# A change to a kernel

A Trainium2 kernel in raw Bass. Each change is traced through the code before it is run; then its result is given, and at the end why.

## The inputs

From the reference program:

~~~python
D_MODEL = 1024
BATCH = 1
SEQ = 256
DEPTH = 2
MIX_WIDTH = D_MODEL
SSD_HEADS = 8
SSD_HEAD_DIM = 64
SSD_INNER = SSD_HEADS * SSD_HEAD_DIM
SSD_GROUPS = 2
SSD_STATE = 128
SSD_CONV = 4
SSD_CHUNK = 256
SSD_XBC = SSD_INNER + 2 * SSD_GROUPS * SSD_STATE
SC_HEADS = 4
SC_HEAD_DIM = 64
SC_WIDTH = SC_HEADS * SC_HEAD_DIM
SC_CONV = 3
NSA_HEADS = 4
NSA_HEAD_DIM = 64
NSA_WIDTH = NSA_HEADS * NSA_HEAD_DIM
NSA_KV = NSA_HEAD_DIM
CMP_BLOCK = 32
CMP_STRIDE = 16
CMP_HIDDEN = 128
SEL_BLOCK = 64
SEL_TOPK = 16
SEL_LOCAL = 2
WINDOW = 512
Q_BLOCK = 128
ROPE_THETA = 10000.0
D_FF = 2752
FFN_CONV = 3
EPS = 1e-6
NEG = -1e30
FORCE = 1e9
IN_SIZES = (SSD_INNER, SSD_XBC, SSD_HEADS, SC_WIDTH, SC_WIDTH, SC_WIDTH, NSA_WIDTH,
            NSA_KV, NSA_KV, NSA_KV, NSA_KV, NSA_KV, NSA_KV, 3 * NSA_HEADS)
N_IN = sum(IN_SIZES)
GRID_W = 64
CTX_LEN = 256
N_MIXERS = 4
N_MOD = 9
D_FF_2 = 2816
ROPE_BASE = 10000.0
ROPE_DIM = 64
NEG_INF = -1e30
MLA_HEADS = 8
MLA_Q_RANK = 512
MLA_NOPE = 128
def setup_inputs(seed=0):
    out = dict(first_inputs(seed))
    for name, value in second_inputs(seed + 1).items():
        if name != "x":
            out[name + "_2"] = value
    return out
def setup_inputs(seed=0):
    import zlib
    import numpy as np
    out = dict(_drawn_inputs(seed))
    spreads = {}
    factors = {'ssd_d': 5.875,
     'ssd_norm_w': 3.509,
     'cmp_k_pos': 8.0,
     'cmp_v_pos': 8.0,
     'ffn_norm_w': 3.17,
     'ffn_conv_b': 3.16,
     'final_norm_w': 2.776,
     'mod_b_2': 2.872,
     'norm_g_2': 8.0,
     'final_norm_g_2': 2.802,
     'mla_q_norm_2': 8.0,
     'mla_kv_norm_2': 8.0,
     'swa_sink_2': 8.0}
    for name, (base, spread) in spreads.items():
        noise = np.random.default_rng([zlib.crc32(name.encode()), seed]).standard_normal(out[name].shape)
        drawn = base * np.exp(spread * noise) if base else spread * noise
        out[name] = jnp.asarray(drawn.astype(out[name].dtype))
    for name, factor in factors.items():
        out[name] = (out[name] * factor).astype(out[name].dtype)
    return out
~~~

## The kernel

This version passes the check below. Parts that the changes do not touch are left out, as marked.

~~~python
from contextlib import ExitStack
import concourse.bass as bass
import numpy as np
from concourse import mybir
F32 = mybir.dt.float32
F32R = mybir.dt.float32r
ALU = mybir.AluOpType
ACT = mybir.ActivationFunctionType
AXX = mybir.AxisListType.X
P = 128
DM = 1024
KD = DM // P
T = 256
EPS = 1e-6
NEG = -1e30
LAYERS = 2
HEADS, HDIM, GROUPS, STATE = 8, 64, 2, 128
# ... lines 18 to 23 left out
TM = HEADS + 64 + 64 + 12
U_KCVC, U_VCKC, U_KS, U_KW, U_Q, U_SCB, U_SCC, U_SCH, U_XBC, U_Z, U_TILES = 0, 1, 2, 3, 4, 6, 8, 10, 12, 20, 24
PAD = 3
UW = PAD + T
# ... lines 28 to 30 left out
RAW = 4
HALVES = 2
PANEL = 2048
# ... lines 34 to 50 left out
IN_ORDER = (0, 1, 3, 7, 8, 9, 10, 11, 12, 5, 6, 4)
IN_PANELS = len(IN_ORDER)
# ... lines 53 to 58 left out
SPLIT_AT = {}
# ... lines 60 to 65 left out
        SPLIT_AT[_at] = len(SPLIT_AT)
# ... lines 67 to 86 left out
FRONT = tuple(k * TM + T - TM for k in range(2, KD + 1, 2))
FRONT = tuple(zip((0,) + FRONT[:-1], FRONT))
FRONT_HALVES = ((0, FRONT[1][1]), (FRONT[1][1], FRONT[3][1]))
# ... lines 90 to 101 left out
def whole_norm(tiles, a=0, b=T):
# ... lines 103 to 107 left out
    out, at = {}, 0
# ... lines 109 to 112 left out
PARAMS, PARAM_W = table(
# ... lines 114 to 124 left out
        self.at = {}
    def take(self, name, n):
        base = self.at.get(name, 0)
        self.at[name] = base + n
        return base
# ... lines 130 to 152 left out
    at = KD * P if (name, n) == raws_of(name, 1)[-1] and name.endswith("_in") else 0
# ... lines 154 to 163 left out
def half_slot(name, n):
    return SPLIT_AT[name, n] % HALVES
def two_blocks(nc, xT, ctxT, params_d, consts_d, weights, out_d):
    ctx = ExitStack()
    with ctx:
        bytes_at = [nc.sbuf_base + 31 & ~31]
        def sb(name, shape, dt=F32, at=None):
            off = bytes_at[0] if at is None else at
            size = 4 * int(np.prod(shape[1:])) + 31 & ~31
            if at is None:
                bytes_at[0] += size
            assert off + size <= nc.sbuf_usable_end, name
            return nc.alloc_sbuf_tensor_at("sb_" + name, shape, dt, offset=off)
        sems = {}
        def S(name):
            if name not in sems:
                sems[name] = ctx.enter_context(nc.semaphore(name))
            return sems[name]
        raw = [sb(f"raw{s}", [P, PANEL]) for s in range(RAW)]
        w_hi = [sb(f"w_hi{s}", [P, PANEL], F32R) for s in range(HALVES)]
        w_lo = [sb(f"w_lo{s}", [P, PANEL], F32R) for s in range(HALVES)]
        res = sb("res", [P, KD, 2 * T])
        H = bytes_at[0]
        bytes_at[0] += 32768
        h_wide = [sb(f"h_{n}", [P, KD, 2 * T], F32R, at=H + 16384 * i) for i, n in enumerate(("hi", "lo"))]
        h_thin = [sb(f"hx_{n}", [P, KD, T], F32R, at=H + 8192 * i) for i, n in enumerate(("hi", "lo"))]
# ... lines 190 to 195 stand in the diff
        kvv = sb("kvv", [P, T], at=H + 28672)
        sct = sb("sct", [P, 2, T], at=H + 26624)
        M = bytes_at[0]
# ... lines 199 to 202 left out
        normed_f = sb("normed", [P, KD, 2 * T], at=M)
        first_squares = sb("first_squares", [P, KD, T], at=M + 16384)
        params = sb("params", [P, PARAM_W])
# ... lines 206 to 208 left out
        sq = sb("sq", [P, 2, 2 * T])
        sq_sum = sb("sq_sum", [P, 2 * T])
        eps = sb("eps", [P, 1])
        eps_squared = sb("eps_squared", [P, 1])
        first_gain = sb("first_gain", [P, KD])
# ... lines 214 to 219 stand in the diff
        sbS = sb("sbS", [P, 2, 512], at=A)
# ... lines 221 to 231 left out
        products = sb("products", [P, DM], at=A + 6144)
# ... lines 233 to 249 left out
        bank = [ctx.enter_context(nc.psum_tensor(f"bank{b}", [P, 512], F32)) for b in range(8)]
        def par(name, a=0, b=None):
            at, w = PARAMS[name]
            return params[:, at + a:at + (w if b is None else b)]
        def con(name, a=0, b=None):
            at, w = CONSTS[name]
            return consts[:, at + a:at + (w if b is None else b)]
# ... lines 257 to 261 left out
        U, at = region(0, U_TILES, UW)
        xc, at = region(at, 8, T)
        xdt, at = region(at, 2, INNER)
        yss = U[:, 0:4, PAD:UW]
        nsa_y = U[:, 4:6, PAD:UW]
        krq, at = region(at, 4, T)
        tm, at = region(at, 2, TM)
        acsT, at = region(at, T)
        nPCT, at = region(at, 2, P)
        lat_hi = sb("lat_hi", [P, 6, 512], F32R, at=M)
        lat_lo = [sb(f"lat_lo{i}", [P, 3, 512], F32R, at=H + 16384 * i + 10240) for i in range(2)]
        key_rope, at = region(6 * 512, 512)
# ... lines 274 to 284 left out
        sq_q, at = region(KD * 2 * T, 8, T)
        sq_qrot, at = region(at, 8, T)
        sq_k, at = region(at, SWA_KV, 512)
        sq_v, at = region(at, 4, T)
# ... lines 289 to 297 left out
        def h_of(N):
            return h_wide if N > T else h_thin
# ... lines 300 to 305 left out
        def mod(l, c, k, s):
            q = (l * N_MOD + c) * KD + k
            return modT[:, q, s:s + 1]
# ... lines 309 to 318 left out
        rstd_spread = bank[7][:, T:2 * T]
# ... lines 320 to 322 left out
        def in_bank(j):
            return bank[(j + 1) % 2 if j < 9 else 0]
# ... lines 325 to 332 left out
        def streams(n):
            return [(s, s * T) for s in range(n // T)]
        block = ctx.enter_context(nc.Block())
        @block.sync
        def _(sp):
            for q in (0, 2):
# ... lines 339 to 347 stand in the diff
                sp.wait_ge(S("raw_free"), k + 1)
                slot = raw_slot(name, n)
# ... lines 350 to 356 stand in the diff
            sp.wait_ge(S("stored"), 16 * (KD // 2))
# ... lines 358 to 374 left out
        def _(pe):
            tally = Tally()
            take = tally.take
            def mm(out, lhsT, rhs, start, stop):
                return nc.tensor.matmul(out, lhsT, rhs, start=start, stop=stop, skip_group_check=True)
            def mm3(out, w, x, start, stop):
                (wh, wl), (xh, xl) = w, x
                mm(out, wh, xh, start, False)
                mm(out, wh, xl, False, False)
                return mm(out, wl, xh, False, stop)
# ... lines 385 to 388 left out
            def panel(name, n):
                pe.wait_ge(S("raw_free"), RAW_AT[raws_of(name, n)[-1]] + 1 + RAW)
                slot = half_slot(name, n)
                return w_hi[slot], w_lo[slot]
# ... lines 393 to 405 left out
            def both(pair, *index):
                return tuple(x[index] for x in pair)
            def cols(w, a, n=P):
                return both(w, slice(None), slice(a, a + n))
# ... lines 410 to 422 left out
            def keep_clock(n):
                for _ in range(n):
                    mm(bank[1][:, 0:P], inv[512][:, :], inv[256][:, :], True, True)
            def sum_tokens(squares, start, stop):
                for b in range(2):
                    last = mm(token_sum(b), squares[:, b * P:(b + 1) * P], inv[1024][:, 0:4], start and b == 0, stop)
                return last
            def spread_rstd(i):
                pe.wait_ge(S("rstd_ready"), i + 1)
# ... lines 432 to 437 stand in the diff
                c = take("rms_done", 1)
                pe.wait_ge(S("rms_done"), c)
                pe.wait_ge(S("norm_sq"), b + KD - 1)
                pe.wait_ge(S("sq_added"), a + KD - 2)
# ... lines 442 to 474 left out
                def ready(k=K - 1):
                    pe.wait_ge(S("norm_split"), b + (k + 1) * per)
# ... lines 477 to 479 left out
                def ready(s, k=KD - 1):
                    pe.wait_ge(S("norm_split"), b + order.index(s) * KD + k + 1)
# ... lines 482 to 653 left out
            def mixers(l):
# ... lines 655 to 694 stand in the diff
                    o = in_bank(1)[:, t * T:(t + 1) * T]
# ... lines 696 to 699 left out
                    if t == 0:
                        panel(L + "_in", IN_ORDER[1])
# ... lines 702 to 716 stand in the diff
                            last.then_inc(S("panels_used"), 1)
                in_steps(32, 56)
                pe.wait_ge(S("consts_in"), 16)
                pe.wait_ge(S("in_evac"), e + 3)
# ... lines 721 to 895 left out
                last.then_inc(S("norm_sum"), 1)
                flips(3)
                pe.wait_ge(S("head_rstd_ready"), l + 1)
                for b in range(2):
                    last = mm(head_rstd[:, b * P:(b + 1) * P], rstd[:, b:b + 1].to_broadcast([P, P]), ident, True, True)
# ... lines 901 to 907 stand in the diff
                pe.wait_ge(S("nsa_out"), n0 + 4)
                for n in (2, 3):
                    ws[n] = panel(L + "_out", n)
                    if n == 3:
# ... lines 912 to 938 stand in the diff
# ... lines 939 to 1184 left out
        def _(act):
            take = Tally().take
            def run(out, in_, func, **kw):
                return nc.scalar.activation(out, in_, func, **kw)
            def panel_done(name, n):
                act.wait_ge(S("panels_used"), SPLIT_AT[name, n] + 1)
# ... lines 1191 to 1206 left out
                    def ahead():
                        if n < begun:
                            pass
                        elif n + 2 < count:
                            high(name, n + 2)
                        elif after and (n == count - 2 or not defer):
                            high(after, n + 2 - count)
# ... lines 1214 to 1222 left out
            def root_by_token(n):
                act.wait_ge(S("norm_sum"), n)
                sums = bank[7][:, 0:8].rearrange("p (b c) -> p b c", b=2)[:, :, 0]
                run(rstd[:, 0:2], sums, ACT.Sqrt, bias=eps[:, :]).then_inc(S("rms_done"), 1)
# ... lines 1227 to 1238 left out
            def second_high(i):
# ... lines 1240 to 1247 left out
                else:
                    if half == 0:
                        act.wait_ge(S(f"landed{raw_slot('l1_in', 2)}"), landed_value("l1_in", 2))
                    ks = slice(half * KD // 2, (half + 1) * KD // 2)
                    last = run(split_part("l1_in", 2, w_hi[s])[:, :, ks, :],
                               landed_part("l1_in", 2, raw[raw_slot("l1_in", 2)])[:, :, ks, :], ACT.Copy)
                    if half:
                        last.then_inc(S("high"), 1)
            def res_square(N, layers=False):
                run(root_warm[:, :], eps[:, :], ACT.Sqrt)
                b = take("res_done", KD)
# ... lines 1259 to 1273 stand in the diff
                a = take("sq_added", KD - 3)
                c = take("norm_sum", 2)
# ... lines 1276 to 1291 left out
            def enter(after, tools, shift, first=True, x_done=None, c_half=None):
# ... lines 1293 to 1324 left out
                for n in range(KD, 2 * KD):
# ... lines 1326 to 1367 stand in the diff
                def body(n, ahead):
# ... lines 1369 to 1509 left out
            def mixers(l):
                L = f"l{l}"
# ... lines 1512 to 1536 stand in the diff
                def silu_xbc(t):
                    act.wait_ge(S("xbc_conv"), x + t + 1)
                    run(xc[:, t, :], xc[:, t, :], ACT.Silu).then_inc(S("xbc_ready"), 1)
                def condition(i):
                    if l == 0:
                        rows = cond[:, :, :].rearrange("p s (q k) -> p s q k", k=KD)
                        act.wait_ge(S("cond_spread"), i + 1)
                        for j in range(4):
                            k, s = divmod(4 * i + j, 2)
# ... lines 1546 to 1553 stand in the diff
                        run(gate[:, :, :], tm[:, :, 136:148], ACT.Exp, scale=-1.0).then_inc(S("dt_exp"), 1)
                        run(ea[:, :], par(f"a_log{l}"), ACT.Exp).then_inc(S("dt_exp"), 1)
                act.wait_ge(S("raw_free"), RAW_AT[L + "_cmp", 1] + 1 + RAW)
                run(hid_parts[:, :], bank[6][:, 0:P], ACT.Copy).then_inc(S("hid_copied"), 1)
# ... lines 1558 to 1560 left out
# ... lines 1561 to 1573 stand in the diff
                evacuate(8)
# ... lines 1575 to 1577 left out
                def ssd_gap(t):
# ... lines 1579 to 1581 left out
                    for h2 in range(2):
                        hh, p, src = 2 * t + h2, decays[t % 2], bank[2 + 2 * (t % 2) + h2]
# ... lines 1584 to 1632 left out
# ... lines 1633 to 1639 stand in the diff
# ... lines 1640 to 1648 left out
# ... lines 1649 to 1655 stand in the diff
                copies(3)
                for i in range(2):
                    act.wait_ge(S("sc_ready"), 2 * l + i + 1)
                    run(h_thin[0][:, 4 + i, :], sct[:, i, :], ACT.Copy).then_inc(S("mix_high"), 1)
                high_y = take("ssd_scaled", 4)
                for k in range(4):
                    act.wait_ge(S("ssd_scaled"), high_y + k + 1)
                    run(h_thin[0][:, k, :], yss[:, k, :], ACT.Copy).then_inc(S("ssd_high"), 1)
                out(3)
# ... lines 1665 to 1680 stand in the diff
            ffn2_wide("m0a", "mla_down", (0, 3))
# ... lines 1682 to 1830 left out
        def _(dve):
# ... lines 1832 to 1834 left out
            def panel_done(name, n):
                dve.wait_ge(S("panels_used"), SPLIT_AT[name, n] + 1)
# ... lines 1837 to 1843 left out
            def front_low(name, i):
                if i == 0 and name == "l0_in":
                    dve.wait_ge(S("front_high"), 2)
                else:
                    dve.wait_ge(S("high"), SPLIT_AT[name, 0] + 1)
                if i:
                    dve.wait_ge(S("raw_free"), RAW_AT[name, 0] + RAW)
                s, at = half_slot(name, 0), slice(*FRONT_HALVES[i])
                V.tensor_tensor(w_lo[s][:, at], raw[raw_slot(name, 0)][:, at], w_hi[s][:, at].bitcast(F32),
                                ALU.subtract).then_inc(S("raw_free" if i else "front_low"), 1)
# ... lines 1854 to 1889 left out
                    def ahead():
                        if n + 2 < count:
                            low(name, n + 2)
                        elif after == "l1_in":
                            front_low(after, n + 2 - count)
                        elif after and (n == count - 2 or not defer):
                            low(after, n + 2 - count)
                        if n < count - 1 or not defer:
                            chunks(name, n)
# ... lines 1899 to 1906 left out
            def rms(K, N):
                c = take("rms_done", 1)
                dve.wait_ge(S("rms_done"), c + 1)
                link(V.reciprocal(rstd[:, 0:N], rstd[:, 0:N]))
            def rms_by_token(i):
                c = take("rms_done", 1)
# ... lines 1913 to 1931 stand in the diff
                    ins = V.tensor_tensor(lo, f, hi.bitcast(F32), ALU.subtract)
                else:
                    ins = V.scalar_tensor_tensor(lo, f, shift, hi.bitcast(F32), ALU.add, ALU.subtract)
                ins.then_inc(S("norm_split"), 1)
# ... lines 1936 to 2021 left out
            def down(name, N, after, gate_of=None, last=True):
                per = 2 * T // N
                def body(n, ahead):
                    if n % per == per - 1:
                        m = n // per
                        panel_done(name, n)
                        if pair_tile_of(name, m):
                            low_half = bank[4 + m % 2][:, T:2 * T]
                            link(V.scalar_tensor_tensor(res[:, m, 0:T], low_half, mod(*gate_of, m, 0), res[:, m, 0:T],
# ... lines 2031 to 2036 stand in the diff
# ... lines 2037 to 2177 left out
                def raw_low(k):
                    dve.wait_ge(S("norm_high"), b + k + 1)
                    hi, lo = (x[:, 0:T] for x in raw_of(k, gate_of))
                    V.scalar_tensor_tensor(lo, res[:, k, 0:T], gain(k), hi.bitcast(F32), ALU.mult,
                                           ALU.subtract).then_inc(S("norm_split"), 1)
# ... lines 2183 to 2243 left out
            def rope(out, x, rot, cos, sin, n, sem, work):
# ... lines 2245 to 2249 left out
                link(V.tensor_tensor(x2, x, c, ALU.mult))
# ... lines 2251 to 2263 stand in the diff
                if l:
# ... lines 2265 to 2272 left out
                def dt_biased():
                    dve.wait_ge(S("in_evac"), e + 1)
                    b2 = par(f"dt_bias{l}").unsqueeze(1).to_broadcast([P, 2, HEADS])
                    link(V.tensor_tensor(x.rearrange("p (b h) -> p b h", b=2), tm[:, :, 0:HEADS], b2, ALU.add))
                    V.scalar_tensor_tensor(dtw[:, 0, :], x, -1.0, x, ALU.mult, ALU.max).then_inc(S("dt_raw"), 1)
                def dt_soft():
# ... lines 2279 to 2293 left out
                    link(V.tensor_scalar(gate[:, :, :], gate[:, :, :], 1.0, None, ALU.add))
# ... lines 2295 to 2302 stand in the diff
                    link(V.tensor_tensor(xs, x, cos, ALU.mult))
                    return rs, xs
                def queries():
                    rs, xs = turned(U[:, U_Q:U_Q + 2, PAD:UW], 3)
# ... lines 2307 to 2312 stand in the diff
                        parts = ident.rearrange("p (c j n) -> p c j n", c=2, j=2)
                        V.memset(kc[:, :, :], 0.0)
                        V.tensor_tensor(pick[:, :, :], parts[:, :, 0, 0:N_CMP], parts[:, :, 1, 0:N_CMP], ALU.add)
# ... lines 2316 to 2323 stand in the diff
                    for c, kv in enumerate((kvr, kvv)):
# ... lines 2325 to 2339 left out
                def short_conv(t):
# ... lines 2341 to 2360 stand in the diff
                    mod_part("l1_in", IN_ORDER[1], 0)
# ... lines 2362 to 2370 stand in the diff
                conv(3)
# ... lines 2372 to 2376 left out
# ... lines 2377 to 2387 stand in the diff
                    V.tensor_copy(kc[rows, h2, :], bank[6][rows, 160:160 + N_CMP])
# ... lines 2389 to 2399 stand in the diff
                keep = con("cmp_keep").rearrange("p (b t) -> p b t", b=2)
# ... lines 2401 to 2474 left out
                out(1)
# ... lines 2476 to 2481 stand in the diff
                maxes(2)
# ... lines 2483 to 2485 left out
                maxes(3)
# ... lines 2487 to 2492 stand in the diff
                dve.wait_ge(S("rms_done"), roots + 1)
                V.reciprocal(rstd[:, 0:2], rstd[:, 0:2]).then_inc(S("head_rstd_ready"), 1)
# ... lines 2495 to 2503 left out
                for k in range(4):
                    dve.wait_ge(S("ssd_high"), y2 + k + 1)
                    V.tensor_tensor(h_thin[1][:, k, :], yss[:, k, :], h_thin[0][:, k, :].bitcast(F32),
                                    ALU.subtract).then_inc(S("mixed"), 1)
# ... lines 2508 to 2520 stand in the diff
            ffn2_wide("m0a", 0, 2, "mla_down", (0, 3))
# ... lines 2522 to 2679 left out
def tiles_of(w):
    K, M = w.shape
# ... lines 2682 to 2701 left out
        at, w = CONSTS[name]
# ... lines 2703 to 2718 left out
        put("cos" + name, np.tile(np.cos(ang), (4, 1)))
# ... lines 2720 to 2734 left out
    par = np.zeros((P, PARAM_W), np.float32)
    def put(name, v):
        at, w = PARAMS[name]
# ... lines 2738 to 2748 left out
        z, xbc, dt, scb, scc, sch, q, kc, vc, ks, vs, kw, vw, g = np.split(wi, cuts[:-1], axis=1)
# ... lines 2750 to 2819 left out
    for name, count, width, _ in STREAM:
# ... lines 2821 to 2829 left out
~~~

## The check

Each version is built for the chip and then run in the instruction-level simulator with its race detector on. The run must end, and the outputs must be finite and agree with the reference within bounds. A version can fail by a data race, a semaphore race, a deadlock, NaN or inf, wrong values, a read of memory that it has not written, or a refusal by the build. The simulator fills memory that was never written with NaN and refuses most reads of bytes that still belong to an earlier tile.

## Change 1, to the kernel above

~~~diff
--- before.py
+++ after.py
@@ -190,6 +190,7 @@
         raw_in = [sb(f"raw_{n}", [P, KD - 1, RAW_W], F32R, at=H + 16384 + 7232 * i) for i, n in enumerate(("hi", "lo"))]
         ropet = sb("ropet", [P, 2, 2 * T], at=H + 16384)
         cbT = sb("cbT", [P, GROUPS, 384], at=H + 20480)
+        turns = sb("turns", [P, 2, T], at=H + 20480)
         tpos = sb("tpos", [P, CMP_BLOCK * N_CMP + 20], at=H + 23552)
         tpos_of = tpos[:, 0:CMP_BLOCK * N_CMP].rearrange("p (c i n) -> p c i n", c=2, i=CMP_BLOCK // 2)
         kvr = sb("kvr", [P, T], at=H + 25600)
@@ -214,6 +215,7 @@
         root_warm = sb("root_warm", [P, 1])
         gate_shift = sb("gate_shift", [P, 2])
         rstd = sb("rstd", [P, 2 * T])
+        rstd_of, rstd_squared = rstd[:, T:2 * T], sq_sum[:, T:2 * T]
         inv = {n: sb(f"inv{n}", [P, P]) for n in (1024, 512, 256)}
         A = bytes_at[0]
         bytes_at[0] += 12288
@@ -339,9 +341,9 @@
                 sp.dma_start(res[:, 2 * q:2 * q + 2, 0:T], xT[:, 2 * q:2 * q + 2, :]).then_inc(S(f"x_in{q}"), 16)
             sp.sem_inc(S("raw_free"), RAW)
             for k, (name, n, width) in enumerate(ORDER):
-                if (name, n) == ("l0_in", 1):
+                if (name, n) == ("l0_in", IN_ORDER[3]):
                     sp.dma_start(params[:, KD:PARAM_W], params_d[:, KD:PARAM_W]).then_inc(S("params_in"), 16)
-                if (name, n) == ("l0_in", IN_ORDER[2]):
+                if (name, n) == ("l0_in", IN_ORDER[4]):
                     sp.dma_start(consts[:, P:CONST_W], consts_d[:, P:CONST_W]).then_inc(S("consts_in"), 16)
                 if (name, n) == ("l0_out", 0):
                     sp.dma_start(res[:, :, T:2 * T], ctxT).then_inc(S("ctx_in"), 16)
@@ -350,7 +352,10 @@
                 src = weights[name][n]
                 if name == "mod":
                     src = weights[name][n * P:(n + 1) * P].rearrange("q p k -> q (p k)")
-                sp.dma_start(raw[slot][:, 0:width], src[:, 0:width]).then_inc(S(f"landed{slot}"), 16)
+                begin = FRONT_HALVES[0][1] if k == 0 else 0
+                if begin:
+                    sp.dma_start(raw[slot][:, 0:begin], src[:, 0:begin]).then_inc(S("front_landed"), 16)
+                sp.dma_start(raw[slot][:, begin:width], src[:, begin:width]).then_inc(S(f"landed{slot}"), 16)
             for i in range(KD // 2):
                 sp.wait_ge(S("final_out"), 2 * i + 2)
                 sp.dma_start(out_d[:, 2 * i:2 * i + 2, :], normed_f[:, 2 * i:2 * i + 2, 0:T]).then_inc(S("stored"), 16)
@@ -432,6 +437,23 @@
                 for b in range(2):
                     last = mm(rstd_spread[:, b * P:(b + 1) * P], rstd[:, b:b + 1].to_broadcast([P, P]), ident, True, True)
                 last.then_inc(S("rstd_spread"), 1)
+            def first_sums():
+                for p in range(3):
+                    pe.wait_ge(S("first_added"), p + 1)
+                    sum_tokens(first_squares[:, 2 * p, :], p == 0, False)
+                pe.wait_ge(S("first_sq"), KD)
+                sum_tokens(first_squares[:, KD - 2, :], False, False)
+                sum_tokens(first_squares[:, KD - 1, :], False, True).then_inc(S("norm_sum"), 1)
+                take("rms_done", 1)
+            def token_sums():
+                b = take("norm_sq", KD)
+                a = take("sq_added", KD - 2)
+                c = take("rms_done", 1)
+                pe.wait_ge(S("rms_done"), c)
+                pe.wait_ge(S("sq_added"), a + KD - 2)
+                pe.wait_ge(S("norm_sq"), b + KD)
+                sum_tokens(sq_sum, True, False)
+                sum_tokens(sq[:, 1, :], False, True).then_inc(S("norm_sum"), 1)
             def norm_by_token(i, busy):
                 b = take("norm_sq", KD)
                 a = take("sq_added", KD - 2)
@@ -655,40 +677,34 @@
                 L = f"l{l}"
                 ready = split_input(T)
                 h = h_thin
-                e = take("in_evac", IN_PANELS)
-                scaled = KD * l
-                keep_clock(1 if l else 2)
-                for n, products in ((1, 2), (2, 2 if l else 1), (3, 1)):
-                    pe.wait_ge(S("norm_scaled"), scaled + n)
-                    keep_clock(products)
+                e = take("in_evac", 10)
+                q = take("in_scaled", 8)
+                front_high, front_low = w_hi[half_slot(L + "_in", 0)], w_lo[half_slot(L + "_in", 0)]
+                if l:
+                    pe.wait_ge(S("high"), SPLIT_AT[L + "_in", 0] + 1)
+                for k in range(KD):
+                    if l == 0 and k < KD - 2:
+                        pe.wait_ge(S("front_high"), k // 2 + 1)
+                    elif l == 0:
+                        pe.wait_ge(S("high"), 1)
+                    ready(k)
+                    for tb in range(2):
+                        o, x = bank[2 + tb][:, 0:T], both(h, slice(None), k, slice(tb * P, (tb + 1) * P))
+                        mm(o, x[0], front_high[:, k * TM:k * TM + T], k == 0, False)
+                        mm(o, x[1], front_high[:, k * TM:k * TM + T], False, False)
+                for k in range(KD):
+                    if l == 0 and k == 0:
+                        pe.wait_ge(S("front_low"), 1)
+                    if k == (0 if l else KD // 2):
+                        panel(L + "_in", 0)
+                    for tb in range(2):
+                        last = mm(bank[2 + tb][:, 0:T], h[0][:, k, tb * P:(tb + 1) * P],
+                                  front_low[:, k * TM:k * TM + T], False, k == KD - 1)
+                last.then_inc(S("panels_used"), 1)
                 if l == 0:
-                    front_high, front_low = w_hi[half_slot(L + "_in", 0)], w_lo[half_slot(L + "_in", 0)]
-                    for k in range(KD):
-                        if k < KD - 2:
-                            pe.wait_ge(S("front_high"), k // 2 + 1)
-                        else:
-                            pe.wait_ge(S("high"), 1)
-                        ready(k)
-                        for tb in range(2):
-                            o, x = bank[2 + tb][:, 0:T], both(h, slice(None), k, slice(tb * P, (tb + 1) * P))
-                            mm(o, x[0], front_high[:, k * TM:k * TM + T], k == 0, False)
-                            mm(o, x[1], front_high[:, k * TM:k * TM + T], False, False)
-                    for k in range(KD):
-                        if k == 0:
-                            pe.wait_ge(S("front_low"), 1)
-                        if k == KD // 2:
-                            panel(L + "_in", 0)
-                        for tb in range(2):
-                            last = mm(bank[2 + tb][:, 0:T], h[0][:, k, tb * P:(tb + 1) * P],
-                                      front_low[:, k * TM:k * TM + T], False, k == KD - 1)
+                    first_sums()
                 else:
-                    w = panel(L + "_in", 0)
-                    for k in range(KD):
-                        ready(k)
-                        for tb in range(2):
-                            last = mm3(bank[2 + tb][:, 0:T], both(h, slice(None), k, slice(tb * P, (tb + 1) * P)),
-                                       cols(w, k * TM, T), k == 0, k == KD - 1)
-                last.then_inc(S("panels_used"), 1)
+                    token_sums()
                 slot = half_slot(L + "_in", IN_ORDER[1])
                 pe.wait_ge(S("high"), SPLIT_AT[L + "_in", IN_ORDER[1]] + 1)
                 for t in range(2):
@@ -702,15 +718,24 @@
                     for k in range(KD):
                         at = (t * KD + k) * P
                         last = mm(o, w_lo[slot][:, at:at + P], h[0][:, k, :], False, k == KD - 1)
+                    if t == 0:
+                        if l == 0:
+                            pe.wait_ge(S("ident_in"), 16)
+                        spread_rstd(l)
                 last.then_inc(S("panels_used"), 1)
                 held = {}
+                def taken(i):
+                    if 3 <= i < 10 or i == 11:
+                        pe.wait_ge(S("in_scaled"), q + (i - 2 if i < 10 else 8))
+                    else:
+                        pe.wait_ge(S("in_evac"), e + min(i, 9) + 1)
                 def in_steps(a, b):
                     for i in range(a, b):
                         j, t, k = i // 16, i // 8 % 2, i % 8
                         if t == k == 0:
                             held[0] = panel(L + "_in", IN_ORDER[j])
                             if j >= 3:
-                                pe.wait_ge(S("in_evac"), e + (j if j > 9 else j - 1))
+                                taken(j - 1 if j > 9 else j - 2)
                         last = mm3(in_bank(j)[:, t * T:(t + 1) * T], cols(held[0], (t * KD + k) * P),
                                    both(h, slice(None), k), k == 0, k == KD - 1)
                         if t and k == KD - 1:
@@ -901,7 +926,7 @@
                 last.then_inc(S("head_rstd_spread"), 1)
                 product(3)
                 ws[0] = panel(L + "_out", 0)
-                pe.wait_ge(S("in_evac"), e + IN_PANELS)
+                taken(11)
                 out_part(0, MIXED)
                 ws[1] = panel(L + "_out", 1)
                 out_part(1, MIXED)
@@ -912,27 +937,13 @@
                         pe.wait_ge(S("res_done"), r + 2)
                     out_part(n, MIXED)
             pe.wait_ge(S("fills"), 5)
-            keep_clock(10)
-            for p in range(3):
-                pe.wait_ge(S("first_added"), p + 1)
-                sum_tokens(first_squares[:, 2 * p, :], p == 0, False)
-                keep_clock(2 if p < 2 else 1)
-            pe.wait_ge(S("first_sq"), KD - 1)
-            sum_tokens(first_squares[:, KD - 2, :], False, False)
-            pe.wait_ge(S("first_sq"), KD)
-            sum_tokens(first_squares[:, KD - 1, :], False, True).then_inc(S("norm_sum"), 1)
-            take("rms_done", 1)
-            keep_clock(2)
-            pe.wait_ge(S("ident_in"), 16)
-            spread_rstd(0)
+            keep_clock(14)
             for l in range(LAYERS):
                 mixers(l)
                 ffn1_raw(l)
                 if l == LAYERS - 1:
                     norm(KD, T, 1024, at=T)
                 down(f"l{l}_down", T, take("ff_mid", FF1_TILES))
-                if l < LAYERS - 1:
-                    norm_by_token(l + 1, 1)
             sums = ffn2_wide("m0a", first_norm(), order=(1, 0), sums_at=2)
             h = h_wide
             first_panels("mla_down", (0, 1), stream_input((0, 1)), sums)
@@ -1259,15 +1270,18 @@
                 c = take("norm_sum", 0)
                 one, _ = square_apart(KD, lambda k: res[:, k, 0:N], N, 7)
                 def tile(k):
+                    if layers and k == KD - 1:
+                        second_high(0)
                     act.wait_ge(S("res_done"), b + k + 1)
+                    if layers:
+                        run(h_thin[0][:, k, :], res[:, k, 0:T], ACT.Identity,
+                            scale=par("attn_norm1", k, k + 1)).then_inc(S("norm_high"), 1)
                     one(k)
-                    if k == KD - 1:
-                        if layers:
-                            second_high(0)
+                    if k == KD - 1 and layers:
+                        for i in range(1, 4):
+                            second_high(i)
+                    elif k == KD - 1:
                         root_by_token(c + 1)
-                        if layers:
-                            second_high(1)
-                            second_high(2)
                 return tile
             def square_by_stream():
                 run(root_warm[:, :], eps[:, :], ACT.Sqrt)
@@ -1326,42 +1340,15 @@
                     if n == KD and c_half:
                         c_half()
                     tile(n)
-            def high_input(N, shift=None, K=KD, between=None):
-                b = take("norm_scaled", K * (N // T))
-                h = h_of(N)[0]
-                n = 0
-                for k in range(K):
-                    for s, at in streams(N):
-                        n += 1
-                        act.wait_ge(S("norm_scaled"), b + n)
-                        if shift:
-                            last = run(h[:, k, at:at + T], normed_f[:, k, at:at + T], ACT.Identity,
-                                       bias=mod(*shift, k, s))
-                        else:
-                            last = run(h[:, k, at:at + T], normed_f[:, k, at:at + T], ACT.Copy)
-                        last.then_inc(S("norm_high"), 1)
-                        if between and n == 3:
-                            between()
             def first_input():
-                b = take("norm_scaled", KD)
                 slot, s = raw_slot("l0_in", 0), half_slot("l0_in", 0)
-                def front(i):
+                for i in range(4):
                     if i == 0:
+                        act.wait_ge(S("front_landed"), 16)
+                    if i == 2:
                         act.wait_ge(S(f"landed{slot}"), landed_value("l0_in", 0))
                     at = slice(*FRONT[i])
                     run(w_hi[s][:, at], raw[slot][:, at], ACT.Copy).then_inc(S("front_high" if i < 3 else "high"), 1)
-                def tiles(*ks):
-                    for k in ks:
-                        act.wait_ge(S("norm_scaled"), b + k + 1)
-                        run(h_thin[0][:, k, :], normed_f[:, k, 0:T], ACT.Copy).then_inc(S("norm_high"), 1)
-                front(0)
-                tiles(0)
-                front(1)
-                tiles(1, 2)
-                front(2)
-                tiles(3, 4)
-                front(3)
-                tiles(5, 6, 7)
             def down(name, N, after=None, last=True, begun=0):
                 per = 2 * T // N
                 tile = res_square(N, after == "l1_in") if last else take("res_done", KD)
@@ -1512,25 +1499,34 @@
                 if l == 0:
                     first_input()
                     high("l0_in", 1)
-                else:
-                    high_input(T, between=lambda: second_high(3))
-                e = take("in_evac", IN_PANELS)
+                    take("norm_sum", 1)
+                root_by_token(take("norm_sum", 0))
+                q = take("in_scaled", 8)
+                e = take("in_evac", 10)
                 x = take("xbc_conv", 8)
                 def evacuate(j):
                     n = IN_ORDER[j]
-                    panel_done(L + "_in", n)
                     src = in_bank(j)[:, :].rearrange("p (a t) -> p a t", a=2)
+                    u = U[:, 2 * n - 2:2 * n, PAD:UW]
+                    if 3 <= j < 9:
+                        act.wait_ge(S("in_scaled"), q + j - 2)
+                    else:
+                        panel_done(L + "_in", n)
                     if j == 0:
+                        act.wait_ge(S("rstd_ready"), l + 1)
                         for tb in range(2):
-                            last = run(tm[:, tb, :], bank[2 + tb][:, 0:TM], ACT.Copy)
+                            last = run(tm[:, tb, :], bank[2 + tb][:, 0:TM], ACT.Identity, scale=rstd[:, tb:tb + 1])
                     elif j == 1:
                         last = run(U[:, U_KCVC:U_KS + 1:2, PAD:UW], src, ACT.Copy)
+                    elif j in (7, 8):
+                        last = run(u, u, ACT.Silu)
+                    elif j in (2, 10):
+                        last = run(u, src, ACT.Copy)
                     else:
-                        last = run(U[:, 2 * n - 2:2 * n, PAD:UW], src, ACT.Silu if j in (7, 8) else ACT.Copy)
-                    for t in range(2) if 3 <= j < 7 else ():
-                        q = 2 * (j - 3) + t
-                        last = run(xc[:, q, :], src[:, t, :], ACT.Identity, scale=par(f"conv_w{l}", 4 * q + 3, 4 * q + 4),
-                                   bias=par(f"conv_b{l}", q, q + 1))
+                        for t in range(2):
+                            p = 2 * (j - 3) + t
+                            last = run(xc[:, p, :], u[:, t, :], ACT.Identity, scale=par(f"conv_w{l}", 4 * p + 3, 4 * p + 4),
+                                       bias=par(f"conv_b{l}", p, p + 1))
                     last.then_inc(S("in_evac"), 1)
                 def ahead(j):
                     high(*((L + "_in", IN_ORDER[j + 2]) if j + 2 < IN_PANELS else (L + "_out", j + 2 - IN_PANELS)))
@@ -1546,8 +1542,12 @@
                             last = run(rows[:, s, :, k], bank[7][:, j * P:(j + 1) * P], ACT.Silu, scale=float(DM))
                         last.then_inc(S("cond_act"), 1)
                 for j in range(6):
-                    evacuate(j)
-                    ahead(j)
+                    if j in (1, 2):
+                        evacuate(j)
+                        ahead(j)
+                    else:
+                        ahead(j)
+                        evacuate(j)
                     if j == 1:
                         act.wait_ge(S("dt_raw"), l + 1)
                         run(dtw[:, 1, :], dtw[:, 0, :], ACT.Exp, scale=-1.0).then_inc(S("dt_exp"), 1)
@@ -1561,13 +1561,13 @@
                 for t in range(4):
                     silu_xbc(t)
                 condition(0)
+                ahead(6)
                 evacuate(6)
-                ahead(6)
                 silu_xbc(4)
                 silu_xbc(5)
                 condition(1)
+                ahead(7)
                 evacuate(7)
-                ahead(7)
                 silu_xbc(6)
                 silu_xbc(7)
                 condition(2)
@@ -1633,7 +1633,6 @@
                 ahead(8)
                 ssd_gap(2)
                 ssd_exp(2)
-                evacuate(9)
                 ssd_gap(3)
                 ssd_exp(3)
                 ahead(9)
@@ -1649,7 +1648,7 @@
                 out(1)
                 copies(2)
                 run(root_warm[:, :], eps[:, :], ACT.Sqrt)
-                evacuate(11)
+                panel_done(L + "_in", IN_ORDER[11])
                 out(2)
                 nsa_high(0)
                 root_y()
@@ -1665,16 +1664,15 @@
                 nsa_high(1)
                 ahead(11)
                 project_raw(L + "_out", L + "_up", lambda k: par(f"ffn_norm{l}", k, k + 1))
+            act.dma_start(params[:, 0:KD], params_d[:, 0:KD]).then_inc(S("gain_in"), 16)
             for q in (1, 3):
                 act.dma_start(res[:, 2 * q:2 * q + 2, 0:T], xT[:, 2 * q:2 * q + 2, :]).then_inc(S(f"x_in{q}"), 16)
-            act.dma_start(params[:, 0:KD], params_d[:, 0:KD]).then_inc(S("gain_in"), 16)
             act.dma_start(consts[:, 0:P], consts_d[:, 0:P]).then_inc(S("ident_in"), 16)
             act.wait_ge(S("fills"), 5)
             run(root_warm[:, :], eps[:, :], ACT.Sqrt)
             for k in range(KD):
                 act.wait_ge(S(f"x_in{k // 2}"), 16)
                 run(first_squares[:, k, :], res[:, k, 0:T], ACT.Square).then_inc(S("first_sq"), 1)
-            root_by_token(take("norm_sum", 1) + 1)
             for l in range(LAYERS):
                 mixers(l)
                 ffn1(l, f"l{l + 1}_in" if l + 1 < LAYERS else "m0a_up0")
@@ -1913,19 +1911,28 @@
                 dve.wait_ge(S("rms_done"), c + 1)
                 V.reciprocal(rstd[:, 0:2], rstd[:, 0:2]).then_inc(S("rstd_ready"), 1)
                 dve.wait_ge(S("rstd_spread"), i + 1)
-            def low_input(i, gain, shift=None):
-                rms_by_token(i)
-                b = take("norm_high", KD)
-                done = take("norm_split", KD) + KD
-                for n in range(KD + 2):
+            def raw_low(l, k):
+                V.scalar_tensor_tensor(h_thin[1][:, k, :], res[:, k, 0:T], par(f"attn_norm{l}", k, k + 1),
+                                       h_thin[0][:, k, :].bitcast(F32), ALU.mult, ALU.subtract).then_inc(S("norm_split"), 1)
+            def first_input():
+                dve.wait_ge(S("gain_in"), 16)
+                for n in range(KD + 1):
                     if n < KD:
-                        V.scalar_tensor_tensor(normed_f[:, n, 0:T], res[:, n, 0:T], gain(n), rstd_spread, ALU.mult,
-                                               ALU.mult).then_inc(S("norm_scaled"), 1)
-                    if n >= 2:
-                        k = n - 2
-                        dve.wait_ge(S("norm_high"), b + k + 1)
-                        input_low(normed_f[:, k, 0:T], h_thin, k, slice(0, T), shift and mod(*shift, k, 0))
-                return done
+                        dve.wait_ge(S(f"x_in{n // 2}"), 16)
+                        V.tensor_scalar(h_thin[0][:, n, :], res[:, n, 0:T], par("attn_norm0", n, n + 1), None,
+                                        ALU.mult).then_inc(S("first_high"), 1)
+                    if n:
+                        dve.wait_ge(S("first_high"), n)
+                        raw_low(0, n - 1)
+                front_low("l0_in", 0)
+                front_low("l0_in", 1)
+                for p in range(3):
+                    dve.wait_ge(S("first_sq"), 2 * p + 2)
+                    out = first_squares[:, 2 * p, :]
+                    V.tensor_tensor(out, out, first_squares[:, 2 * p + 1, :], ALU.add).then_inc(S("first_added"), 1)
+            def second_input(k):
+                dve.wait_ge(S("norm_high"), take("norm_high", 1) + 1)
+                raw_low(1, k)
             def input_low(f, h, k, at, shift):
                 hi, lo = (x[:, k, at] for x in h)
                 if shift is None:
@@ -2031,6 +2038,8 @@
                                                         ALU.mult, ALU.add))
                         add_tile(m, N, gate_of)
                     ahead()
+                    if after == "l1_in" and n % per == per - 1 and n >= per:
+                        second_input(m - 1)
                 sweep(name, KD * per, body, after, defer=last)
             def ffn1(l, after):
                 name = f"l{l}"
@@ -2251,13 +2260,16 @@
                 V.tensor_tensor(out, r, x2, ALU.add).then_inc(S(sem), 1)
                 dve.wait_ge(S(sem), take(sem, 1) + 1)
             def mixers(l):
-                split_done = low_input(l, lambda k: par(f"attn_norm{l}", k, k + 1))
+                split_done = take("norm_split", KD) + KD
                 if l == 0:
-                    front_low("l0_in", 0)
-                    front_low("l0_in", 1)
-                    dve.wait_ge(S("params_in"), 16)
+                    first_input()
+                else:
+                    second_input(KD - 1)
                 low(f"l{l}_in", 1)
-                e = take("in_evac", IN_PANELS)
+                e, scaled = take("in_evac", 10), take("in_scaled", 8)
+                roots = take("rms_done", 1)
+                dve.wait_ge(S("rms_done"), roots + 1)
+                V.reciprocal(rstd[:, 0:2], rstd[:, 0:2]).then_inc(S("rstd_ready"), 1)
                 dve.wait_ge(S("norm_split"), split_done)
                 V.memset(tpos[:, CMP_BLOCK * N_CMP:], 0.0)
                 link(V.memset(U[:, U_SCC:U_Z, 0:PAD], 0.0))
@@ -2295,8 +2307,8 @@
                     link(V.reciprocal(gate[:, :, :], gate[:, :, :]))
                 def turned(x, bank_at):
                     r = bank[bank_at][:, :].rearrange("p (a t) -> p a t", a=2)
-                    sin = con("sin1").unsqueeze(1).to_broadcast([P, 2, T])
-                    cos = con("cos1").unsqueeze(1).to_broadcast([P, 2, T])
+                    sin = turns[:, 0, :].unsqueeze(1).to_broadcast([P, 2, T])
+                    cos = turns[:, 1, :].unsqueeze(1).to_broadcast([P, 2, T])
                     rs = ropet[:, 0, :].rearrange("p (a t) -> p a t", a=2)
                     xs = ropet[:, 1, :].rearrange("p (a t) -> p a t", a=2)
                     V.tensor_tensor(rs, r, sin, ALU.mult)
@@ -2307,6 +2319,8 @@
                     link(V.tensor_tensor(krq[:, 2:4, :], rs, xs, ALU.add))
                 def keys():
                     dve.wait_ge(S("consts_in"), 16)
+                    V.tensor_tensor(turns[:, 0, :], con("sin1"), rstd_of, ALU.mult)
+                    link(V.tensor_tensor(turns[:, 1, :], con("cos1"), rstd_of, ALU.mult))
                     dve.wait_ge(S("rotated"), l + 1)
                     rs, xs = turned(U[:, U_KCVC:U_KS + 1:2, PAD:UW], 2)
                     if l == 0:
@@ -2316,8 +2330,9 @@
                     low_rows, high_rows = halves
                     V.tensor_tensor(kvr[low_rows, :], rs[low_rows, 0, :], xs[low_rows, 0, :], ALU.add)
                     V.tensor_tensor(kvr[high_rows, 0:T - 1], rs[low_rows, 0, 1:T], xs[low_rows, 0, 1:T], ALU.add)
-                    V.tensor_copy(kvv[low_rows, :], U[high_rows, U_KCVC, PAD:UW])
-                    V.tensor_copy(kvv[high_rows, 0:T - 1], U[high_rows, U_KCVC, PAD + 1:UW])
+                    V.tensor_tensor(kvv[low_rows, :], U[high_rows, U_KCVC, PAD:UW], rstd_of[high_rows, :], ALU.mult)
+                    V.tensor_tensor(kvv[high_rows, 0:T - 1], U[high_rows, U_KCVC, PAD + 1:UW], rstd_of[high_rows, 1:T],
+                                    ALU.mult)
                     V.tensor_tensor(krq[:, 0, :], rs[:, 1, :], xs[:, 1, :], ALU.add)
                     V.tensor_tensor(krq[low_rows, 1, :], rs[high_rows, 1, :], xs[high_rows, 1, :], ALU.add)
                     link(V.tensor_tensor(krq[high_rows, 1, :], rs[low_rows, 1, :], xs[low_rows, 1, :], ALU.add))
@@ -2341,20 +2356,32 @@
                     cc = U[:, U_SCC + t, :]
                     w = par(f"sc_w{l}", 3 * t, 3 * t + 3)
                     o = sct[:, t, :]
-                    dve.wait_ge(S("in_evac"), e + 11)
+                    dve.wait_ge(S("in_evac"), e + 10)
                     link(V.tensor_tensor(cc[:, PAD:UW], cc[:, PAD:UW], U[:, U_SCH + t, PAD:UW], ALU.mult))
                     link(V.tensor_scalar(o, cc[:, 3:3 + T], w[:, 2:3], None, ALU.mult))
                     link(V.scalar_tensor_tensor(o, cc[:, 2:2 + T], w[:, 1:2], o, ALU.mult, ALU.add))
                     link(V.scalar_tensor_tensor(o, cc[:, 1:1 + T], w[:, 0:1], o, ALU.mult, ALU.add))
                 def short_gate(t):
-                    dve.wait_ge(S("in_evac"), e + IN_PANELS)
                     V.tensor_tensor(sct[:, t, :], sct[:, t, :], U[:, U_SCB + t, PAD:UW], ALU.mult).then_inc(S("sc_ready"), 1)
+                def spread_in():
+                    dve.wait_ge(S("rstd_spread"), l + 1)
+                    link(V.tensor_copy(rstd_of, rstd_spread))
+                    V.tensor_tensor(rstd_squared, rstd_of, rstd_of, ALU.mult)
+                def scale_in(j):
+                    n = IN_ORDER[j]
+                    panel_done(f"l{l}_in", n)
+                    x = (rstd_squared if j == 9 else rstd_of).unsqueeze(1).to_broadcast([P, 2, T])
+                    V.tensor_tensor(U[:, 2 * n - 2:2 * n, PAD:UW], in_bank(j)[:, :].rearrange("p (a t) -> p a t", a=2), x,
+                                    ALU.mult).then_inc(S("in_scaled"), 1)
                 def in_low(j):
                     low(f"l{l}_in", IN_ORDER[j])
-                dt_biased()
                 in_low(2)
                 if l:
                     mod_part("l1_in", IN_ORDER[0], 1)
+                else:
+                    dve.wait_ge(S("params_in"), 16)
+                dt_biased()
+                spread_in()
                 in_low(3)
                 dt_soft()
                 if l:
@@ -2362,9 +2389,11 @@
                     mod_part("l1_in", IN_ORDER[1], 1)
                 in_low(4)
                 keys()
+                scale_in(3)
                 in_low(5)
                 queries()
                 conv(0)
+                scale_in(4)
                 in_low(6)
                 conv(1)
                 conv(2)
@@ -2377,11 +2406,13 @@
                 last.then_inc(S("acs_ready"), 1)
                 if l == 0:
                     conditions(0, 4)
+                scale_in(5)
                 in_low(7)
                 if l == 0:
                     conditions(4, 8)
                 conv(4)
                 conv(5)
+                scale_in(6)
                 ck = take("cmp_kv", 1)
                 dve.wait_ge(S("cmp_kv"), ck + 1)
                 for h2, rows in enumerate(halves):
@@ -2389,11 +2420,13 @@
                 V.tensor_copy(vc[:, :], bank[6][0:N_CMP, 192:256]).then_inc(S("kv_ready"), 1)
                 if l == 0:
                     conditions(8, 12)
+                scale_in(7)
                 in_low(8)
                 conv(6)
                 conv(7)
                 if l == 0:
                     conditions(12, 16)
+                scale_in(8)
                 d, n0 = 4 * l, 4 * l
                 causal = con("causal").rearrange("p (b t) -> p b t", b=2)
                 cadd = con("cmp_add").rearrange("p (b t) -> p b t", b=2)
@@ -2476,6 +2509,7 @@
                 if l:
                     probs(0)
                 mats(3)
+                scale_in(9)
                 out(2)
                 maxes(1)
                 out(3)
@@ -2487,6 +2521,7 @@
                 short_conv(0)
                 short_conv(1)
                 probs(3)
+                scale_in(11)
                 low(f"l{l}_out", 0)
                 mixed_low(2)
                 roots = take("rms_done", 1)
@@ -2508,13 +2543,6 @@
                 mixed_low(3)
                 low(f"l{l}_out", 1)
                 project_raw(f"l{l}_out", f"l{l}_up", lambda k: par(f"ffn_norm{l}", k, k + 1), at=out_bank)
-            for p in range(3):
-                dve.wait_ge(S("first_sq"), 2 * p + 2)
-                out = first_squares[:, 2 * p, :]
-                V.tensor_tensor(out, out, first_squares[:, 2 * p + 1, :], ALU.add).then_inc(S("first_added"), 1)
-            dve.wait_ge(S("gain_in"), 16)
-            for q in range(KD // 2):
-                dve.wait_ge(S(f"x_in{q}"), 16)
             for l in range(LAYERS):
                 mixers(l)
                 ffn1(l, f"l{l + 1}_in" if l + 1 < LAYERS else "m0a_up0")
~~~

### Trace

1. Hunks in order.
- New `turns` at H+20480, 2048 B, over `cbT`. New views `rstd_of` = rstd[T:2T] and `rstd_squared` = sq_sum[T:2T].
- SP: params and consts DMAs move two panels later; panel 0 is split, its first part on `front_landed`.
- PE: `first_sums` and `token_sums` added. The panel 0 product precedes the norm sums, and `spread_rstd` moves inside panel 1. Bank waits go through `taken`.
- ACT: `high_input` and the `norm_scaled` waits go. `res_square` writes h_thin[0]. Evacuations 9 and 11 leave ACT; 3 to 8 wait on `in_scaled`.
- DVE: `low_input` goes; `first_input`, `second_input`, `spread_in` and `scale_in` arrive. Rope uses `turns`.

2. Algebra. h now holds x·gain, so every panel needs one factor rstd. IN_ORDER is (0,1,3,7,8,9,10,11,12,5,6,4).
- j=0: token-major, `scale=rstd[:, tb:tb+1]` per partition.
- j=1 and j=2 are raw copies. Both addends of the rope carry the factor through `turns`, and `kvv` is multiplied by `rstd_of`.
- j=3..8 (tiles 12 to 23): scaled before conv and before Silu.
- j=9 (tiles 8,9, SCC) gets the square; j=10 (SCH) gets none. `short_conv` multiplies them, giving the two factors required.
- j=11 (SCB) gets one.
The values agree.

3. Semaphore counts. `in_scaled` has j=3..9 and 11: eight, matching take 8. `in_evac` has j=0..8 and 10: ten. `taken(i)` for 3≤i<10 waits q+i-2: i=3 gives 1, i=9 gives 7. `taken(11)` gives 8, and `taken(10)` gives e+min(10,9)+1 = e+10, which is j=10. Each matches issue order.

4. PSUM banks 0 and 1. j=3 uses bank 0 after j=1: `taken(1)`. j=5 uses bank 0 after j=3: `taken(3)`, q+1. j=9 uses bank 0 after j=7: `taken(7)`, q+5. j=10 waits `taken(9)` and j=11 waits `taken(10)`, all in bank 0. No matmul meets a reader.

5. Start of layer 0. DVE waits `gain_in`, then `x_in{n // 2}`; tile n is multiplied and `raw_low` follows after `first_high` ≥ n, so hi k has completed before lo k reads it. The last trip, n=8, handles tile 7. PE waits `norm_split` through `ready(k)`. ACT fronts 0 and 1 end at FRONT[1][1], exactly `begin`; front 2 waits `landed`. DVE `front_low` 0 waits `front_high` 2 and reads only that half. No unlanded byte is read.

6. Can the first norm cycle? ACT does all eight squares, the fronts and `high("l0_in", 1)` before its root. DVE adds the pairs after both `front_low` calls. PE sums after panel 0. DVE then does `low(l0_in,1)`, waits `rms_done` and takes the reciprocal. PE reaches `spread_rstd(0)` after half of panel 1, whose low part was issued before that wait. Every wait points backward.

7. Does U overwrite `first_squares` (M+16384 to M+24576)? Tiles of U step 1036 B, so tiles 16 to 19 lie inside it, and the DVE memset reaches their pads. It follows `dve.wait_ge(S("rms_done"), roots + 1)`; the root follows `norm_sum`, the last PE sum. Ordered.

8. Params arrive later now. DVE waits `params_in` before `dt_biased`. ACT's first uses, `a_log` and then conv_w, follow its `dt_raw` wait. The consts wait stands in `keys`, ahead of the `turns` products. Both are covered.

9. `rstd_spread` in bank 7. PE writes it after `rstd_ready`, hence after ACT read the sums. `spread_in` waits `rstd_spread` and copies it with `link`; the square follows. Later bank 7 writers include the condition spreads. Their exact PE waits are left out; DVE `conditions(0, 4)` follows `spread_in` on the same queue.

10. `turns` against `cbT`. Its last reader is `queries`. `cbT` needs the later XBC tiles, whose conv(4..7) come after `queries` on DVE. `ropet` ends at H+20480 and `tpos` starts at H+23552, so neither overlaps it. Both `turns` products precede their use with a link on the second. The two-input operations of `kvv` take high rows on both sides, so their start quadrants agree.

11. Mutual waits of ACT and DVE. ACT evacuate(3) needs scale_in(3), which DVE issues before conv(0). evacuate(4) needs scale_in(4), before conv(2). evacuate(5) needs scale_in(5), which DVE issues after `conditions(0, 4)`: does that call wait on ACT `condition(0)`, now behind evacuate(5)? Its body is left out. In the passing order `conditions(4, 8)` precedes conv(4), while ACT `condition(1)` follows silu 4, so the call cannot require its own ACT step; with a lag of one step the new order also progresses. PE panel 7 already needed `in_low(7)`, which stands just after scale_in(5). For panels 6 to 8 each scale likewise precedes the next low or the conv that ACT consumes.

12. scale_in(9) stands after `mats(3)`, while PE panel 10 waits for it. If PE began panel 10 before the products behind `ssd_gap(3)`, a cycle would arise. PE's placement is left out, so this stays a risk without a printed failure.

13. Same-engine reads. scale_in(9) writes SCC and short_conv reads it after `in_evac` e+10; that increment follows panel 10, which followed `taken(9)`. This proves completion. For SCB, the call site of `short_gate` is left out; the head reciprocal after scale_in(11) feeds PE's spread, which can close the order if the gate follows a wait on that.

14. Removed waits on weight slots. `ahead(0)` and `ahead(3)` to `ahead(7)` now precede their evacuation, and evacuate(9) no longer waits before `ahead(9)`. They are safe only if `high` itself waits for the slot; its body is left out. The bare `panel_done` kept for j=11 also protects h_thin, which nsa_high and the mixed copies overwrite after the input products.

15. Layer 1. ACT `tile(k)` writes hi after `res_done`. DVE calls `second_input(m-1)` at n=3 (tile 0), ... n=15 (tile 6), then tile 7 in `mixers`: eight waits for eight `norm_high`. ACT's tile 6 precedes `second_high(0)`, so no cycle shows. Writing h_thin during down needs the up products finished, which PE order plus `res_done` gives; where the middle activations lie is left out. PE writes banks 2 and 3 early; the printed down bank is 4 + m % 2. `token_sums` waits `sq_added` 6 and `norm_sq` 8, so sq_sum and sq[:,1] are complete. Root value: `take("norm_sum", 0)` is 1 in layer 0; in layer 1 it depends on `square_apart` taking one, consistent with the old `c + 1`.

16. Weighing. No printed line yields a fault; counts, banks and algebra close. The open risks are a missing slot wait inside `high`, a PE cycle at scale_in(9), and the early h_thin writes. The riskiest new access is the h_thin write during layer 0's down, closed by the `act.wait_ge(S("res_done"), b + k + 1)` behind PE's order. The forecast is a pass.

Verdict before the run: it passes the check (chance of passing: 77 in 100).

### Result

The version failed with a data race.

~~~text
RaceCondition: Single-core race (core 0)
READ(sb_mid_72) without proper synchronization with prior op WRITE(sb_mid_72) which is DVE instruction #262, but this READ is only synchronized with DVE instructions through #255.
Prior Instruction I-19309 : DVE TensorTensor wait:S[panels_used]>=12 out=[dt.float32@sb_mid_72_set+1557:[[11264, 128], [259, 2], [1, 256]]] in=[dt.float32@bank0_set:[[512, 128], [1, 512]], dt.float32@sb_rstd_86_set+256:[[512, 128], [0, 2], [1, 256]]] op=AluOpType.mult  update:S[in_scaled]++1
Current Instruction I-19317 : DVE TensorTensor out=[dt.float32@sb_sct_70_set:[[512, 128], [1, 256]]] in=[dt.float32@sb_sct_70_set:[[512, 128], [1, 256]], dt.float32@sb_mid_72_set+1557:[[11264, 128], [1, 256]]] op=AluOpType.mult  update:S[sc_ready]++1
~~~

## Trying a fix

Step 13 left this pair open. The writer, I-19309, is `scale_in(11)`, DVE #262: it starts at element 1557 = 6 * 259 + 3, tile `U_SCB` past its pad. The reader, I-19317, is `short_gate(0)`, likewise at 1557, synchronized only through #255. Issue order on one engine does not prove the write complete. The change moved this write from ACT's `evacuate(11)` to DVE and deleted the gate's `in_evac` wait, leaving none for its replacement. A repair can supply a wait for the eighth `in_scaled` increment of the layer. Inside `short_gate` it covers both tiles wherever the left-out calls stand. The count 8 * (l + 1) depends on no name that a left-out line might rebind. The SCC product is covered by `in_evac` e + 10, through `taken(9)`.

~~~diff
--- before.py
+++ after.py
@@ -2363,4 +2363,5 @@
                     link(V.scalar_tensor_tensor(o, cc[:, 1:1 + T], w[:, 0:1], o, ALU.mult, ALU.add))
                 def short_gate(t):
+                    dve.wait_ge(S("in_scaled"), 8 * (l + 1))
                     V.tensor_tensor(sct[:, t, :], sct[:, t, :], U[:, U_SCB + t, PAD:UW], ALU.mult).then_inc(S("sc_ready"), 1)
                 def spread_in():
~~~

Each layer increments `in_scaled` eight times, on DVE alone, with panel 11 last. So 8 or 16 proves that the SCB tiles are written before either gate reads them. The failing order already issues the write first, so the wait needs nothing later on the same queue and closes no cycle. The main risk is a second fault behind the first: the early `h_thin` writes and the reordered start of layer 1 may not yet have been judged. That lowers an otherwise firm forecast. Chance of passing: 77 in 100.

The patched version passed the check.

The run confirms that waiting for eight `in_scaled` increments per layer orders the gate after its write; the patched version was not run on a chip. The patch cures the fault and undoes no part of the change. "wherever the left-out calls stand" is too wide: a gate placed before `scale_in(11)` would wait forever on its own queue. The message, for `short_gate(0)`, and the passing run show that the order is right.

## Why change 1 failed

The rule comes from the message: program order on DVE does not count as completion. The Trainium skill's page "VectorE: DVE Perf Modes" also denies that DRAIN makes a same-engine read-after-write safe. Before the change ACT wrote the tile, and `dve.wait_ge(S("in_evac"), e + IN_PANELS)` at the head of the gate protected the read.

On a chip harm is unlikely. After `scale_in(11)` the printed code issues at least `V.reciprocal(rstd[:, 0:2], rstd[:, 0:2])`, likely before the gate, whose call is not printed. That page measured that one intervening DVE operation removes the staleness. This is a measurement rather than a guarantee, and this kernel's case is not run.

The trace in hindsight. Step 13 reached the right pair and dropped it: "the head reciprocal after scale_in(11) feeds PE's spread, which can close the order if the gate follows a wait on that". That supposed a protecting wait which no printed line shows. Step 16 then said "No printed line yields a fault" and did not list the gate among the open risks.

The printed diff had the evidence. `short_conv` had its wait rewritten to `e + 10`, while `short_gate` lost its wait and got nothing, although `in_scaled` now carries the completion of its input. Step 2 had already noted that j=11 is the SCB panel, and step 3 that its increment is the eighth, so the missing wait value was at hand. Step 1 listed the removed `norm_scaled` waits but not this one.

The remaining counts that can be checked hold: eight `in_scaled`, ten `in_evac`, and eight `norm_high` waits in layer 1. The risks left open in steps 12 and 14 produced no failure in the patched version, which keeps those lines.

To carry over. When a producer moves from another engine onto its consumer's own engine, check that the consumer's old cross-engine wait was replaced by one on the new producer's semaphore or by an explicit drain, or that another wait follows from the write's completion, as `in_evac` e + 10 does for the SCC tiles. Queue order on DVE alone leaves the read-after-write unordered.
